# A change to a kernel

A Trainium2 kernel in raw Bass. Each change is traced through the code before it is run; then its result is given, and at the end why.

## The inputs

From the reference program:

~~~python
D_MODEL = 2048
BATCH = 1
SEQ = 256
DEPTH = 1
D_MIX = D_MODEL
D_POOL = D_MIX // 4
D_HYENA = 3 * D_MIX // 8
D_GMLP = D_MIX - D_POOL - D_HYENA
POOL_WINDOWS = (2, 4, 8, 16)
N_POOL_GROUPS = len(POOL_WINDOWS)
POOL_GROUP_DIM = D_POOL // N_POOL_GROUPS
HYENA_GROUP_DIM = 128
N_HYENA_GROUPS = D_HYENA // HYENA_GROUP_DIM
FILTER_BANDS = 16
FILTER_EMB = 1 + 2 * FILTER_BANDS
FILTER_HIDDEN = 64
DECAY_TARGET = 1e-2
FAST_DECAY_PCT = 0.3
SLOW_DECAY_PCT = 1.5
CHUNK = 128
GMLP_HEAD_DIM = 128
N_GMLP_HEADS = D_GMLP // GMLP_HEAD_DIM
D_IN_PROJ = D_POOL + 3 * D_HYENA + 2 * D_GMLP
D_FF = 5632
CONV_WIDTH = 3
RMS_EPS = 1e-6
LN_EPS = 1e-5
N_MIXERS = 4
Q_BLOCK = 128
EPS = 1e-6
FOX_HEADS = 16
FOX_HEAD_DIM = D_MODEL // FOX_HEADS
LRU_WIDTH = 2688
LRU_BLOCKS = 16
LRU_BLOCK_DIM = LRU_WIDTH // LRU_BLOCKS
CONV_WIDTH_2 = 4
LRU_C = 8.0
SB_HEADS = 16
SB_HEAD_DIM = D_MODEL // SB_HEADS
MLSTM_HEADS = 4
MLSTM_QK_DIM = D_MODEL // 2 // MLSTM_HEADS
MLSTM_CHUNK = 64
def setup_inputs(seed=0):
    out = dict(first_inputs(seed))
    for name, value in second_inputs(seed + 1).items():
        if name != "x":
            out[name + "_2"] = value
    return out
def setup_inputs(seed=0):
    import zlib
    import numpy as np
    out = dict(_drawn_inputs(seed))
    spreads = {}
    factors = {'pool_b': 2.668,
     'hy_short_b': 5.814,
     'hy_filt_freq1': 8.0,
     'hy_filt_freq2': 8.0,
     'gm_ln_b': 6.35,
     'ffn_conv_b': 3.434}
    for name, (base, spread) in spreads.items():
        noise = np.random.default_rng([zlib.crc32(name.encode()), seed]).standard_normal(out[name].shape)
        drawn = base * np.exp(spread * noise) if base else spread * noise
        out[name] = __import__('jax').numpy.asarray(drawn.astype(out[name].dtype))
    for name, factor in factors.items():
        out[name] = (out[name] * factor).astype(out[name].dtype)
    return out
~~~

## The kernel

This version passes the check below. Parts that the changes do not touch are left out, as marked.

~~~python
import math
from contextlib import ExitStack
import numpy as np
import concourse.bass as bass
from concourse import mybir
F = mybir.dt.float32
R = mybir.dt.float32r
ALU = mybir.AluOpType
ACT = mybir.ActivationFunctionType
AX = mybir.AxisListType
P = 128
T = 256
# ... lines 13 to 16 left out
HY = 768
NH = 16
# ... lines 19 to 23 left out
LN_EPS = 1e-5
NEG = -1e30
MAGIC = 12582912.0
TWO_PI = (6.28125, 0.0019350051879882812, 3.0199160296e-07)
VW = (D + NH) // 8
# ... lines 29 to 35 stand in the diff
IN_GROUPS = []
for _j in range(3):
    IN_GROUPS += [("x1", _j, 512 + HY + 256 * _j), ("v", _j, 512 + 2 * HY + 256 * _j)]
IN_GROUPS += [("gv", _j, 512 + 3 * HY + HY + 256 * _j) for _j in range(3)]
IN_GROUPS += [("x0", _j, 512 + 256 * _j) for _j in range(3)]
IN_GROUPS += [("pool", _j, 256 * _j) for _j in range(2)]
IN_GROUPS += [("gu", _j, 512 + 3 * HY + 256 * _j) for _j in range(3)]
# ... lines 43 to 86 left out
    FOX_PAIR[_kind, _j] = (4, 5) if (_kind, _j) == ("v", 7) else (0, 1) if (len(FOX_PAIR) - (len(FOX_PAIR) > 2)) % 2 == 0 else (2, 3)
V_ORDER = {7: 0, 0: 1, 1: 2, 2: 3, 3: 4, 4: 5, 5: 6, 6: 7}
ROWS = ((U_OUT, KD, (0, 1, 3, 2)), (U_DOWN, FF // P, (1, 0, 2, 3)), (U_FO, KD, (3, 0, 1, 2)), (U_W2, FF2 // P, (1, 0, 2, 3)))
ROW0 = (0, 16, 60, 76)
BANKS = ((4, 5), (6, 7), (0, 1), (2, 3))
# ... lines 92 to 98 stand in the diff
        def sem(name):
            return ctx.enter_context(nc.semaphore(name))
        raw = [sb(f"raw{i}", [P, UN]) for i in range(RAW)]
        whi = [sb(f"whi{i}", [P, UN], R) for i in range(RING)]
        wlo = [sb(f"wlo{i}", [P, UN], R) for i in range(RING)]
        hh = sb("hh", [P, KD, 2 * T], R)
        hhi, hlo = hh[:, :, 0:T], hh[:, :, T:2 * T]
        X = sb("X", [P, KD, T])
        M = sb("M", [P, 18560])
        cols = sb("cols", [P, NCOL])
        ident = sb("ident", [P, P])
        st = sb("st", [P, 80])
        onesr = sb("ones", [P, P], R)
        ones = onesr[:, :].bitcast(F)
# ... lines 113 to 119 stand in the diff
            if len(shape) == 2:
                v = v.rearrange("p (a b) -> p a b", a=shape[0])
            return v
        def col(name, i, p=P):
            return cols[0:p, COLS[name] + i:COLS[name] + i + 1]
        def piece(q):
            return X[:, 2 * q:2 * q + 2, :].rearrange("p c t -> p (c t)")
        actT = view(0, 4096, 16, T)
        CS = view(4096, 1024)
        Cm = CS[:, 0:512].rearrange("p (m t) -> p m t", m=2)
        Sm = CS[:, 512:1024].rearrange("p (m t) -> p m t", m=2)
        kA = view(5120, 1536, 2, HY)
        kB = view(6656, 1536, 2, HY)
        z = view(8192, 1536, 6, T)
        w3 = M[0:64, 9728:11264]
        decay = view(11264, 768, 2, 384)
        hs = view(12032, 768, 2, 384)
        hd = view(12800, 768, 2, 384)
        zT = view(9728, 1536, 2, HY)
        Pq = view(11264, 1536, 2, HY)
        Qq = view(12800, 1536, 2, HY)
        cx = view(14336, 1024, 4, T)
        tmp = view(15360, 1536, 4, 384)
        pp = view(16896, 1152, 4, 288)
        wpool = view(18048, 512, 4, P)
        fa, fn, fh, fe = (M[0:64, 16896 + 256 * i:17152 + 256 * i] for i in range(4))
        f1 = M[0:64, 17920:18048]
        Xf = X[:, :, :].rearrange("p c t -> p (c t)")
        Xt = Xf.rearrange("p (h f) -> p h f", h=2)
        V = Xf[:, 0:1536].rearrange("p (h c) -> p h c", h=2)
# ... lines 150 to 156 stand in the diff
        fv = view(13312, 512, 2, T)
        gfr = view(16384, D)
# ... lines 159 to 171 stand in the diff
        ytok, g1r = view(4096, 4096, 2, D), view(8192, D)
        mact = view(0, 64 * T, 64, T)
        ytail, g3r = view(0, 4096, 2, D), view(16384, D)
        rstd, rtot = st[:, 10:12], st[:, 30:32]
        mu, sq2, rln = st[:, 12:14], st[:, 14:16], st[:, 32:34]
# ... lines 177 to 180 left out
        acc, sqs = view(14336, 512), [view(512 * q, 512) for q in range(8)]
        SS = [st[:, a:a + 8] for a in (0, 48, 56)] * 2
        DROP = [(view(14848, 512), view(15360, 512))] * 3 + [(view(10496, 512), view(11008, 512)), (view(15360, 512), view(15872, 512)),
                                                             (view(4096, 512), view(4608, 512))]
        r_up, r_a, r_aq, r_b, r_y, r_2, r_4, r_t = (st[:, 64 + 2 * n:66 + 2 * n] for n in range(8))
        s_raw = [sem(f"s_raw{i}") for i in range(RAW)]
        s_hi, s_lo, s_unit = sem("s_hi"), sem("s_lo"), sem("s_unit")
# ... lines 188 to 195 stand in the diff
        s_gainf, s_gain1, s_gain3, s_xt, s_xg, s_yg = (sem(n) for n in ("s_gainf", "s_gain1", "s_gain3", "s_xt", "s_xg", "s_yg"))
        s_fmm, s_sine, s_fa, s_sin, s_f3, s_f3d, s_f4, s_f4e, s_zt, s_zte, s_dft, s_dftd, s_pq, s_idft, s_idftd = (
# ... lines 198 to 208 stand in the diff
        for w, groups in ((A["w_in"], IN_GROUPS), (A["w_out"], OUT_ORDER), (A["ffn_w_up"], UP_GROUPS), (A["ffn_w_down"], range(FF // P)),
                          (A["fox_w_in"], FOX_GROUPS), (A["fox_w_out"], range(KD)), (A["mlp_w1"], W1_GROUPS), (A["mlp_w2"], range(FF2 // P))):
            if isinstance(groups[0], int):
                units += [(w[g * P:(g + 1) * P, :], 1, D) for g in groups]
                continue
            for i in range(2 * len(groups)):
                g, half = (i % 2, i // 2) if i < 4 else (i // 2, i % 2)
                n = VW if groups[g][0] == "v" and w is A["fox_w_in"] else 256
# ... lines 217 to 221 left out
        def row_input(stage, c):
            if stage == 0:
                return (s_pd, c + 1) if c < 4 else (s_idftd, 2 * (c - 4) + 2) if c < 10 else (s_mixd, c - 9)
            return ((s_fact, c + 1), (s_pvt, VALUES_ORDER.index(c) + 1 if c < 16 else 0), (s_m2, c + 1))[stage - 1]
        def hycols(blk):
            return [col("hyw", w * 18 + blk) for w in range(3)], col("hyb", blk)
# ... lines 228 to 239 left out
        def sync(e):
# ... lines 241 to 248 left out
            e.dma_start(X[:, 0:4, :], A["x"][:, 0:4, :]).then_inc(s_x[0], 16)
            load(0)
            e.dma_start(X[:, 4:8, :], A["x"][:, 4:8, :]).then_inc(s_x[1], 16)
            load(1)
            e.dma_start(X[:, 8:12, :], A["x"][:, 8:12, :]).then_inc(s_x[2], 16)
            e.dma_start(X[:, 12:16, :], A["x"][:, 12:16, :]).then_inc(s_x[3], 16)
            for i in range(2, NU):
                load(i)
            for q in range(0, 8, 2):
                j, h = QS[q]
                e.wait_ge(s_fd, q + 1)
                e.dma_start(out[:, h, 512 * j:512 * j + 512], Xt[:, h, 512 * j:512 * j + 512]).then_inc(s_outd, 16)
            e.wait_ge(s_outd, 4 * 16)
            e.wait_ge(s_outp, 4 * 16)
        def gpsimd(e):
            e.memset(ones, 1.0).then_inc(s_ones, 1)
            e.wait_ge(s_raw[1], 16)
            e.dma_start(ident[:, :], A["ident"]).then_inc(s_id, 16)
            for dst, src in ((fe[0:33, :], A["feat"]), (f1, A["filt"]), (w3, A["w3"]), (CS, A["cs"]), (wpool, A["pool_w"])):
                e.dma_start(dst, src).then_inc(s_const, 16)
            e.dma_start(decay, A["decay"][:, :, 0:384]).then_inc(s_decay, 16)
            e.wait_ge(s_sq, 8)
            e.wait_ge(s_lx, 16)
            for dst, src in ((lng, A["gm_ln_g"].partition_broadcast(P)), (lnb, A["gm_ln_b"].partition_broadcast(P)), (wsT, A["gm_w_sT"])):
                e.dma_start(dst, src).then_inc(s_ln, 16)
            e.dma_start(f1s[:, :], A["fscale"]).then_inc(s_fscale, 16)
            e.dma_start(edge[:, :], A["edge"]).then_inc(s_edge, 16)
            e.wait_ge(s_f3d, 9)
            e.dma_start(decay, A["decay"][:, :, 384:768]).then_inc(s_decay, 16)
            for i in range(4):
                m, n = i // 2, i % 2
                s = slice(n * 384, n * 384 + 384)
                e.wait_ge(s_dftd, 4 * i + 2)
                e.tensor_tensor(Pq[:, m, s], Pq[:, m, s], tmp[:, 2 * n, :], ALU.subtract).then_inc(s_pq, 1)
                e.wait_ge(s_dftd, 4 * i + 4)
                e.tensor_tensor(Qq[:, m, s], Qq[:, m, s], tmp[:, 2 * n + 1, :], ALU.add).then_inc(s_pq, 1)
            e.wait_ge(s_f4e, 8)
# ... lines 286 to 292 stand in the diff
            e.wait_ge(s_unit, U_UP)
            e.dma_start(gfr, A["gf_row"].partition_broadcast(P)).then_inc(s_gainf, 16)
            e.wait_ge(s_xg, 8)
# ... lines 296 to 307 stand in the diff
            e.dma_start(g3r, A["g3_row"].partition_broadcast(P)).then_inc(s_gain3, 16)
        def scalar(e):
            done = [0]
            def split(upto):
# ... lines 312 to 319 left out
            def sqrt_table():
                e.activation(st[:, 40:41], ones[:, 0:1], ACT.Sqrt)
            def high(q, gname):
                for c in (2 * q, 2 * q + 1):
                    e.activation(hhi[:, c, :], X[:, c, :], ACT.Copy, scale=col(gname, c)).then_inc(s_hx, 1)
# ... lines 325 to 331 left out
            def turned(stage, j, gname):
                e.wait_ge(s_xt, 4 * stage + j + 1)
                for i in range(4):
                    c = 4 * j + i
                    e.activation(hhi[:, c, :], bank[4 + 2 * (j % 2) + i // 2][:, i % 2 * T:i % 2 * T + T], ACT.Copy,
                                 scale=col(gname, c)).then_inc(s_hx, 1)
# ... lines 338 to 368 left out
            def values(h):
                b = 4 + h % 2 if h < 8 else 4 + h % 4
                e.wait_ge(s_pv, VALUES_ORDER.index(h) + 1)
                e.activation(actT[:, h, :], bank[b][:, 0:T], ACT.Copy).then_inc(s_pvt, 1)
            def side(i):
                for what, n in SIDE.get(i, ()):
# ... lines 375 to 395 left out
                    elif what == "norm_square":
                        e.wait_ge(s_mean, 4)
                        e.wait_ge(s_pq, 8)
                        for m in range(2):
                            e.activation(tmp[:, 0:2, :].rearrange("p a b -> p (a b)"), V[:, m, :], ACT.Square,
                                         accum_out=sq2[:, m:m + 1]).then_inc(s_nsq, 1)
                            e.wait_ge(s_nsq, m + 1)
                    elif what == "norm_root":
                        root(2, rln)
                    elif what == "pool":
                        e.wait_ge(s_unit, U_IN + 2 * (12 + n // 2) + 2)
                        e.wait_ge(s_pad, 4)
                        if n:
                            e.wait_ge(s_pg, (0, 6, 13, 21)[n])
# ... lines 410 to 422 left out
                    elif what == "first_out":
# ... lines 424 to 427 left out
                        e.activation(x, x, ACT.Copy, scale=r_a[:, h:h + 1]).then_inc(s_xout, 1)
                    elif what == "scores":
                        s = Sx[:, n % 4, :]
                        mx, sm = st[:, 22 + 2 * (n % 2):24 + 2 * (n % 2)], st[:, 26 + 2 * (n % 2):28 + 2 * (n % 2)]
                        e.wait_ge(s_scd, 4 * n + 4)
                        e.activation(s[:, 0:P], s[:, 0:P], ACT.Exp, bias=mx[:, 0:1], accum_out=sm[:, 0:1]).then_inc(s_ex, 1)
                        e.activation(s[:, P:384], s[:, P:384], ACT.Exp, bias=mx[:, 1:2], accum_out=sm[:, 1:2]).then_inc(s_ex, 1)
                    elif what == "turn":
                        e.wait_ge(s_tp, n + 1)
                        if 2 <= n < 8:
                            e.wait_ge(s_pv, n - 1)
                        e.activation(PT[:, n % 2 if n < 8 else n - 6, :], bank[6 + n % 2][:, 0:384], ACT.Copy).then_inc(s_pt, 1)
# ... lines 440 to 453 left out
            def rows(stage):
                u0, n, _ = ROWS[stage]
                for k in range(n - 1):
                    split(u0 + k + 2)
                    input_high(stage, k + 3)
# ... lines 459 to 470 left out
            e.dma_start(cols[:, :], A["cols"]).then_inc(s_col, 16)
            e.wait_ge(s_ones, 1)
# ... lines 473 to 486 left out
            for g, (kind, j, _) in enumerate(IN_GROUPS):
# ... lines 488 to 491 left out
                elif kind == "gv":
# ... lines 493 to 495 left out
                    for n in range(2):
                        e.activation(V[:, n, 256 * j:256 * j + 256], bank[b + n][:, 0:T], ACT.Gelu_apprx_tanh, scale=rstd[:, n:n + 1],
                                     accum_out=st[:, 16 + 3 * n + j:17 + 3 * n + j]).then_inc(s_gv, 1)
                elif kind == "gu":
                    e.wait_ge(s_unit, i + 2)
                    for n in range(2):
                        small_terms(b + n, actT[:, 10 + 2 * j + n, :]).then_inc(s_gus, 1)
                    for n in range(2):
                        u = actT[:, 10 + 2 * j + n, :]
                        e.wait_ge(s_ginr, 2 * j + n + 1)
                        e.activation(u, u, ACT.Gelu_apprx_tanh).then_inc(s_gelu, 1)
# ... lines 507 to 516 left out
            e.wait_ge(s_gf, 1)
            rows(1)
            joined(1, "g0")
            for g, (kind, j, _) in enumerate(FOX_GROUPS):
                i, pr = U_FOX + 2 * g, FOX_PAIR[kind, j]
                group(i, ahead=(kind, j) != ("v", 6))
                if kind == "v":
# ... lines 524 to 526 left out
                    for n, b in enumerate(pr):
                        e.activation(vt[:, n, VW * j:VW * j + w], bank[b][:, 0:w], ACT.Copy, scale=rtot[:, n:n + 1]).then_inc(s_v, 1)
                if kind != "v" and (kind, j) != ("q", 0):
                    for kd in ("q", "k") if (kind, j) == ("k", 0) else (kind,):
                        e.wait_ge(s_unit, group_done(U_FOX, 0 if kd != kind else g))
                        for n, b in enumerate(FOX_PAIR[kd, j]):
                            if j >= 2:
                                e.wait_ge(s_sc, 2 * j + n - 3)
                            small_terms(b, qk[:, 4 * (j % 2) + n + (2 if kd == "k" else 0), :]).then_inc(s_qks, 1)
                if kind == "v":
                    if j == 7:
                        e.wait_ge(s_gt, 3)
                        e.activation(lex, lna, ACT.Exp).then_inc(s_ga, 1)
                        e.wait_ge(s_gt, 4)
                        e.activation(lln, lu, ACT.Ln).then_inc(s_ga, 1)
# ... lines 542 to 566 left out
            for q in range(1, 8, 2):
                j, h = QS[q]
                e.wait_ge(s_fd, q + 1)
                e.dma_start(out[:, h, 512 * j:512 * j + 512], Xt[:, h, 512 * j:512 * j + 512]).then_inc(s_outp, 16)
        def vector(e):
            done = [0]
            def split(upto):
                while done[0] <= min(upto, NU - 1):
# ... lines 575 to 577 left out
                    e.tensor_tensor(wlo[i % RING][:, 0:n], raw[i % RAW][:, 0:n], whi[i % RING][:, 0:n].bitcast(F), ALU.subtract).then_inc(s_lo, 1)
                    done[0] += 1
            lows = [0]
            def low(q, gname):
                for c in (2 * q, 2 * q + 1):
                    lows[0] += 1
                    e.wait_ge(s_hx, lows[0])
                    e.scalar_tensor_tensor(hlo[:, c, :], X[:, c, :], col(gname, c), hhi[:, c, :].bitcast(F), ALU.mult, ALU.subtract).then_inc(s_lx, 1)
            def turned(j, gname):
                for i in range(4):
# ... lines 588 to 590 left out
                    e.scalar_tensor_tensor(hlo[:, c, :], bank[4 + 2 * (j % 2) + i // 2][:, i % 2 * T:i % 2 * T + T], col(gname, c),
                                           hhi[:, c, :].bitcast(F), ALU.mult, ALU.subtract).then_inc(s_lx, 1)
            def add_square(n):
# ... lines 594 to 596 left out
                e.tensor_tensor(acc, sqs[0] if n == 1 else acc, sqs[n], ALU.add).then_inc(s_sumd, 1)
            reds = [0]
            def reduced(stage, dst):
                reds[0] += 1
                e.wait_ge(s_ss, 8 * stage + 8)
                e.tensor_reduce(dst, SS[stage].rearrange("p (h j) -> p h j", h=2), AX.X, ALU.add).then_inc(s_red, 1)
# ... lines 603 to 611 left out
            def root(n, sums, scale, eps, dst):
                e.tensor_scalar(dst, sums, scale, eps, ALU.mult, ALU.add).then_inc(s_var, 1)
# ... lines 614 to 619 left out
            def input_low(stage, k):
# ... lines 621 to 627 left out
                e.tensor_tensor(hlo[:, row_slot(stage, k), :], src[:, c, :], hhi[:, row_slot(stage, k), :].bitcast(F), ALU.subtract).then_inc(s_alo, 1)
            def conv(kind, j, pair, done):
# ... lines 630 to 634 left out
                for n in range(2):
                    e.wait_ge(s_cvs, 2 * cg + n + 1)
                    e.tensor_tensor(tiles[n][3], bank[pair + n][:, 0:T], tiles[n][3], ALU.add).then_inc(s_cv0, 1)
# ... lines 638 to 640 left out
                for n, (ws, bias, dst, src) in enumerate(tiles):
                    e.wait_ge(s_cv1, 2 * cg + n + 1)
                    e.scalar_tensor_tensor(dst[:, 1:T], src[:, 0:T - 1], ws[0], dst[:, 1:T], ALU.mult, ALU.add).then_inc(s_cv2, 1)
                for n, (ws, bias, dst, src) in enumerate(tiles):
                    e.wait_ge(s_cv2, 4 * cg + n + 1)
                    e.scalar_tensor_tensor(dst[:, 0:T - 1], src[:, 1:T], ws[2], dst[:, 0:T - 1], ALU.mult, ALU.add).then_inc(s_cv2, 1)
            sines = [0]
            def sine(b, b_col, f_col):
# ... lines 649 to 651 left out
                e.tensor_scalar(fa, bank[b][0:64, 0:T], b_col, f_col, ALU.add, ALU.mult).then_inc(s_sine, 1)
                e.wait_ge(s_sine, at + 1)
                e.tensor_scalar(fn, fa, 1.0 / (2 * math.pi), MAGIC, ALU.mult, ALU.add).then_inc(s_sine, 1)
                e.wait_ge(s_sine, at + 2)
                e.tensor_scalar(fn, fn, -MAGIC, None, ALU.add).then_inc(s_sine, 1)
                for n, c in enumerate(TWO_PI):
                    e.wait_ge(s_sine, at + 3 + n)
                    e.scalar_tensor_tensor(fa, fn, -c, fa, ALU.mult, ALU.add).then_inc(s_sine, 1)
                e.wait_ge(s_sine, at + 6)
                e.tensor_scalar(fa, fa, 3.1415925, -3.1415925, ALU.min, ALU.max).then_inc(s_fa, 1)
            def filter3(n):
                for m in range(2):
# ... lines 664 to 674 left out
                    e.tensor_tensor(tmp[:, m, :], hs[:, m, :], hd[:, m, :], ALU.subtract).then_inc(s_f3d, 1)
                    e.tensor_tensor(tmp[:, 2 + m, :], hs[:, m, :], hd[:, m, :], ALU.add).then_inc(s_f3d, 1)
# ... lines 677 to 686 left out
            def idft(j):
                e.wait_ge(s_idft, j + 1)
                e.wait_ge(s_cv2, 4 * CONV["x0", j // 2] + 4)
                e.scalar_tensor_tensor(z[:, j, :], z[:, j, :], col("skip", j), bank[4 + j % 4][:, 0:T], ALU.mult, ALU.add).then_inc(s_idftd, 1)
                e.wait_ge(s_idftd, 2 * j + 1)
# ... lines 692 to 699 stand in the diff
                a0, cur, nxt, dd = pp[:, 0, :], pp[:, 0, :], pp[:, 1, :], cx[:, g, :]
                e.wait_ge(s_unit, U_IN + 2 * (12 + g // 2) + 2)
                e.wait_ge(s_pad, 4)
                e.wait_ge(s_edge, 16)
                if g:
                    e.wait_ge(s_pg, at)
                e.wait_ge(s_pgs, g + 1)
                e.tensor_tensor(a0[:, c:c + T], bank[g][:, 0:T], a0[:, c:c + T], ALU.add).then_inc(s_pg, 1)
                e.wait_ge(s_pg, at + 1)
                e.tensor_tensor(a0[:, c:c + T], a0[:, c:c + T], rb[:, :], ALU.mult).then_inc(s_pg, 1)
                at += 2
                for n in range(g + 1):
# ... lines 712 to 714 left out
                    e.wait_ge(s_pg, at)
                    e.tensor_tensor(nxt[:, e0:e1], cur[:, e0 + left:e1 + left], cur[:, e0 + right:e1 + right], ALU.add).then_inc(s_pg, 1)
                    at += 1
                    cur, nxt = nxt, pp[:, 2 - n % 2, :]
                e.wait_ge(s_pg, at)
                e.tensor_tensor(cur[:, c:c + 8], cur[:, c:c + 8], edge[:, 16 * g:16 * g + 8], ALU.mult).then_inc(s_pg, 1)
                e.tensor_tensor(cur[:, c + T - 8:c + T], cur[:, c + T - 8:c + T], edge[:, 16 * g + 8:16 * g + 16], ALU.mult).then_inc(s_pg, 1)
                e.wait_ge(s_pg, at + 2)
                e.scalar_tensor_tensor(dd, cur[:, c:c + T], 1.0 / (2 << g), a0[:, c:c + T], ALU.mult, ALU.subtract).then_inc(s_pg, 1)
# ... lines 724 to 738 left out
            def gates(pr):
                e.wait_ge(s_rr, 3)
                e.wait_ge(s_fox, 48)
                for n, b in enumerate(pr):
                    e.wait_ge(s_v, n + 1)
                    e.scalar_tensor_tensor(lfx3[:, n, :], bank[b][:, VW - NH:VW], rtot[:, n:n + 1], fb2[:, n, :], ALU.mult, ALU.add).then_inc(s_gt, 1)
                e.wait_ge(s_gt, 2)
                e.scalar_tensor_tensor(lna, lfx, -1.0, lfx, ALU.mult, ALU.min).then_inc(s_gt, 1)
                e.wait_ge(s_ga, 1)
                e.tensor_scalar(lu, lex, 1.0, None, ALU.add).then_inc(s_gt, 1)
                e.wait_ge(s_gt, 4)
                e.tensor_scalar(lum, lu, -1.0, None, ALU.add).then_inc(s_gt, 1)
                e.tensor_scalar(leq, lu, 1.0, None, ALU.is_equal).then_inc(s_gt, 1)
                e.wait_ge(s_gt, 6)
                e.tensor_tensor(lum, lum, leq, ALU.add).then_inc(s_gt, 1)
                e.wait_ge(s_gt, 7)
                e.reciprocal(lum, lum).then_inc(s_gt, 1)
                e.wait_ge(s_ga, 2)
                e.tensor_tensor(lln, lln, leq, ALU.add).then_inc(s_gt, 1)
                e.wait_ge(s_gt, 9)
                e.tensor_tensor(lln, lln, lex, ALU.mult).then_inc(s_gt, 1)
                e.wait_ge(s_gt, 10)
                e.tensor_tensor(lln, lln, lum, ALU.mult).then_inc(s_gt, 1)
                e.wait_ge(s_gt, 11)
                e.scalar_tensor_tensor(lln, lfx, 0.0, lln, ALU.min, ALU.subtract).then_inc(s_gt, 1)
# ... lines 764 to 775 stand in the diff
            def scores(h):
# ... lines 777 to 789 stand in the diff
            def divide(h):
                s = Sx[:, h % 4, :]
                sm = st[:, 26 + 2 * (h % 2):28 + 2 * (h % 2)]
                e.wait_ge(s_ex, 2 * h + 2)
                e.reciprocal(sm, sm).then_inc(s_dv, 1)
                e.wait_ge(s_dv, 3 * h + 1)
                e.tensor_scalar(s[:, 0:P], s[:, 0:P], sm[:, 0:1], None, ALU.mult).then_inc(s_dv, 1)
                e.tensor_scalar(s[:, P:384], s[:, P:384], sm[:, 1:2], None, ALU.mult).then_inc(s_dv, 1)
            def side(i):
                for what, n in SIDE.get(i, ()):
# ... lines 800 to 825 left out
                    elif what == "norm_mean":
                        e.wait_ge(s_gv, 6)
                        e.tensor_reduce(mu, st[:, 16:22].rearrange("p (h q) -> p h q", h=2), AX.X, ALU.add).then_inc(s_mean, 1)
                        e.wait_ge(s_mean, 1)
                        e.tensor_scalar(mu, mu, -1.0 / HY, None, ALU.mult).then_inc(s_mean, 1)
                        e.wait_ge(s_mean, 2)
                        for m in range(2):
                            e.tensor_scalar(V[:, m, :], V[:, m, :], mu[:, m:m + 1], None, ALU.add).then_inc(s_mean, 1)
                    elif what == "norm_root":
                        e.wait_ge(s_nsq, 2)
                        root(2, sq2, 1.0 / HY, LN_EPS, rln)
                    elif what == "norm_apply":
                        e.wait_ge(s_rcp, 2)
                        e.wait_ge(s_ln, 48)
                        for m in range(2):
                            e.scalar_tensor_tensor(V[:, m, :], V[:, m, :], rln[:, m:m + 1], lng, ALU.mult, ALU.mult).then_inc(s_napp, 1)
                            e.wait_ge(s_napp, 2 * m + 1)
                            e.tensor_tensor(V[:, m, :], V[:, m, :], lnb, ALU.add).then_inc(s_napp, 1)
# ... lines 844 to 847 left out
                    elif what == "pool_mix":
                        e.wait_ge(s_pm, n + 1)
                        e.wait_ge(s_cv2, 36)
                        e.tensor_scalar(actT[:, n, :], bank[4 + n][:, 0:T], col("poolb", n), col("pools", n), ALU.add, ALU.mult).then_inc(s_pd, 1)
# ... lines 852 to 880 left out
            def rows(stage):
                u0, n, _ = ROWS[stage]
                for k in range(n - 1):
                    split(u0 + k + 2)
                    input_low(stage, k + 3)
            def joined(stage, gname):
                def added(q):
# ... lines 888 to 890 left out
                    e.tensor_tensor(x, bank[BANKS[j][h]][:, :], x, ALU.add).then_inc(s_xsum, 1)
# ... lines 892 to 914 left out
            for g, (kind, j, _) in enumerate(IN_GROUPS):
# ... lines 916 to 925 left out
                elif kind == "gu":
                    e.wait_ge(s_unit, i + 2)
                    us = [actT[:, 10 + 2 * j + n, :] for n in range(2)]
                    for n in range(2):
                        e.wait_ge(s_gus, 2 * j + n + 1)
                        e.tensor_tensor(us[n], bank[b + n][:, 0:T], us[n], ALU.add).then_inc(s_gu, 1)
                    for n in range(2):
                        e.wait_ge(s_gu, 2 * j + n + 1)
# ... lines 934 to 951 left out
            e.tensor_tensor(g0c, g0c, gfc, ALU.mult).then_inc(s_gf, 1)
            e.wait_ge(s_gf, 1)
            rows(1)
            joined(1, "g0")
            def out_of_psum(kind, j, done):
# ... lines 957 to 959 left out
                for n, b in enumerate(FOX_PAIR[kind, j]):
                    e.wait_ge(s_qks, at + n + 1)
                    e.tensor_tensor(tiles[n], bank[b][:, 0:T], tiles[n], ALU.add).then_inc(s_qk0, 1)
                for n in range(2):
                    e.wait_ge(s_qk0, at + n + 1)
                    e.scalar_tensor_tensor(tiles[n], tiles[n], P ** -0.5 if kind == "q" else 1.0, rb[:, :], ALU.mult, ALU.mult).then_inc(s_qk, 1)
# ... lines 966 to 981 left out
            def behind_attention(q):
# ... lines 983 to 985 left out
                e.scalar_tensor_tensor(x, ytok[:, h, 512 * j:512 * j + 512], r_y[:, h:h + 1], x, ALU.mult, ALU.add).then_inc(s_xres, 1)
            e.wait_ge(s_gain1, 16)
            e.wait_ge(s_xout, 8)
# ... lines 989 to 1004 left out
            for g in range(len(W1_GROUPS)):
                group(U_W1 + 2 * g, ahead=g != len(W1_GROUPS) - 1)
                for k in (2 * g, 2 * g + 1):
                    e.wait_ge(s_ms, k + 1)
                    e.tensor_tensor(mact[:, k, :], bank[2 * (g % 3) + k % 2][:, 0:T], mact[:, k, :], ALU.add).then_inc(s_relu, 1)
# ... lines 1010 to 1024 left out
            for q, (j, h) in enumerate(QS):
                x = Xt[:, h, 512 * j:512 * j + 512]
                e.wait_ge(s_yg, 8 + q + 1)
                e.scalar_tensor_tensor(x, ytail[:, h, 512 * j:512 * j + 512], r_t[:, h:h + 1], x, ALU.mult, ALU.add).then_inc(s_fd, 1)
        def tensor(e):
# ... lines 1030 to 1039 left out
            def spread(n):
                e.wait_ge(s_dg, 2 * n)
                e.matmul(bank[7][:, 0:T], ones, dg[:, :, :].rearrange("p h t -> p (h t)"), start=True, stop=True).then_inc(s_bc, 1)
# ... lines 1043 to 1045 left out
            def values(h):
# ... lines 1047 to 1049 left out
                e.wait_ge(s_pt, h + 1)
                e.wait_ge(s_v, 10 if h < 8 else 12 if h < 10 else 14 if h in (10, 11, 15) else 16)
                if h >= 12:
                    e.wait_ge(s_pvt, VALUES_ORDER.index(h - 4) + 1)
                e.matmul(bank[b][:, 0:P], vt[:, 0, c], p[:, 0:P], start=True, stop=True)
                e.matmul(bank[b][:, P:T], vt[:, 0, c], p[:, P:T], start=True, stop=False)
# ... lines 1056 to 1088 stand in the diff
                        e.wait_ge(s_ones, 1)
                        e.wait_ge(s_sumd, 7)
                        e.matmul(bank[7][:, 0:T], ones, acc[:, 0:T], start=True, stop=False)
                        e.matmul(bank[7][:, 0:T], ones, acc[:, T:2 * T], start=False, stop=True).then_inc(s_tot, 1)
                    elif what == "up_r_out":
# ... lines 1094 to 1150 left out
                    elif what == "pool_mix":
                        e.wait_ge(s_pg, (6, 13, 21, 30)[n])
                        e.wait_ge(s_idftd, 2 * (4, 5, 2, 3)[n] + 1)
                        e.matmul(bank[4 + n][:, 0:T], wpool[:, n, :], cx[:, n, :], start=True, stop=True).then_inc(s_pm, 1)
                    elif what == "mix":
                        mix(n)
                    elif what == "sums":
                        e.wait_ge(s_gt, 12)
                        for h in range(2):
                            e.matmul(bank[5][0:16, 0:T], ln3[:, h, :], tri[:, h, :], start=(h == 0), stop=(h == 1)).then_inc(s_cum, 1)
                        for o in range(2):
                            for h in range(2):
                                e.matmul(bank[4][:, 32 * o:32 * o + NH], tri[:, h, o * P:o * P + P], ln3[:, h, :],
                                         start=(h == 0), stop=(h == 1)).then_inc(s_cum, 1)
                    elif what == "scores":
                        scores(n)
                    elif what == "turn":
                        e.wait_ge(s_dv, 3 * n + 3)
                        if n >= 2:
                            e.wait_ge(s_pt, n - 1)
                        for i in range(3):
                            t = e.transpose(bank[6 + n % 2][:, i * P:i * P + P], Sx[:, n % 4, i * P:i * P + P], ident[:, :])
                        t.then_inc(s_tp, 1)
# ... lines 1174 to 1207 left out
            def rows(stage, free):
                u0, n, order = ROWS[stage]
                for k in range(n):
                    u, s = u0 + k, row_slot(stage, k)
                    wh, wl = whi[u % RING], wlo[u % RING]
                    e.wait_ge(s_hi, u + 1)
                    e.wait_ge(s_alo, ROW0[stage] + k + 1)
                    if k < n - 1:
                        for j in order if k == 0 else range(4):
                            for h, b in enumerate(BANKS[j]):
                                if k == 0 and free[b]:
                                    e.wait_ge(*free[b])
                                e.matmul(bank[b][:, :], hhi[:, s, h * P:h * P + P], wh[:, 512 * j:512 * j + 512], start=k == 0, stop=False)
                                e.matmul(bank[b][:, :], hlo[:, s, h * P:h * P + P], wh[:, 512 * j:512 * j + 512], start=False, stop=False)
                        e.wait_ge(s_lo, u + 1)
                        for j in range(4):
                            for h, b in enumerate(BANKS[j]):
                                t = e.matmul(bank[b][:, :], hhi[:, s, h * P:h * P + P], wl[:, 512 * j:512 * j + 512], start=False, stop=False)
                        t.then_inc(s_unit, 1)
                        continue
                    e.wait_ge(s_lo, u + 1)
                    for j in range(4):
                        c = slice(512 * j, 512 * j + 512)
                        for h, b in enumerate(BANKS[j]):
                            o, tok = bank[b][:, :], slice(h * P, h * P + P)
                            e.matmul(o, hhi[:, s, tok], wh[:, c], start=False, stop=False)
                            e.matmul(o, hlo[:, s, tok], wh[:, c], start=False, stop=False)
                            e.matmul(o, hhi[:, s, tok], wl[:, c], start=False, stop=True).then_inc(s_unit if (j, h) == (3, 1) else s_row, 1)
                        if stage < 2 and j >= 2:
                            turn(stage, j - 2)
            def in_free(g, n):
                if g < 2:
                    return None
                kind, j, _ = IN_GROUPS[g - 2]
                if kind in ("x1", "v", "x0"):
                    return s_cv0, 2 * CONV[kind, j] + n + 1
                if kind == "gv":
                    return s_gv, 2 * j + n + 1
                if kind == "gu":
                    return s_gu, 2 * j + n + 1
                return s_pg, (0, 6, 13, 21)[2 * j + n] + 1
            for u, g, half in groups(U_IN, len(IN_GROUPS)):
                b = 2 * (g % 2)
# ... lines 1251 to 1257 stand in the diff
                return ((s_xsum, 5 + n), (s_xsum, 7 + n), (s_lx, 28))[g]
            for u, g, half in groups(U_UP, len(UP_GROUPS)):
                b = 2 * (g % 3)
                unit(u, half, (b, b + 1), [up_free(g, n) for n in range(2)], "w", 16 if g == 0 else None)
                if u == U_UP:
# ... lines 1263 to 1265 left out
            rows(1, [up_free(n_up + 1, 0), up_free(n_up + 1, 1), up_free(n_up + 2, 0), up_free(n_up + 2, 1), up_free(n_up, 0), up_free(n_up, 1),
                     None, (s_rb, 1)])
            def fox_free(g, n):
# ... lines 1269 to 1273 left out
                return (s_v, 2 * V_ORDER[j] + n + 1) if kind == "v" else (s_qk0, 4 * j + (2 if kind == "k" else 0) + n + 1)
# ... lines 1275 to 1305 left out
def shape_constants():
# ... lines 1307 to 1315 left out
    def rows(m):
        return m.reshape(2, P, -1).transpose(1, 0, 2)
# ... lines 1318 to 1321 left out
    for g, win in enumerate((2, 4, 8, 16)):
# ... lines 1323 to 1325 left out
        edge[g] = np.concatenate([ratio[:8], ratio[-8:]])
    p = np.arange(P)
    mask = np.zeros((P, T), np.float32)
    mask[:, P:][p[None, :] > p[:, None]] = NEG
    return {
        "feat": np.ascontiguousarray(feat.T),
        "decay": np.ascontiguousarray(rows(decay)),
        "cs": cs,
        "fscale": np.ascontiguousarray(fscale.reshape(2, P).T.astype(np.float32)),
        "edge": np.ascontiguousarray(np.broadcast_to(edge.reshape(1, -1), (P, 64))),
        "ident": np.eye(P, dtype=np.float32),
        "tri": np.ascontiguousarray(rows((n[:, None] <= n[None, :]).astype(np.float32))),
        "mask": mask,
    }
def kernel(**inputs):
    import concourse.bacc as bacc
    from concourse.bass_utils import run_bass_kernel_spmd
    g = {k: np.asarray(v) for k, v in inputs.items()}
# ... lines 1344 to 1358 stand in the diff
    fw = g["fox_w_in_2"][0]
    arrays = {
        "x": g["x"][0].T.reshape(KD, P, T).transpose(1, 0, 2), "xt": g["x"][0].reshape(2, P, D).transpose(1, 0, 2),
# ... lines 1362 to 1368 stand in the diff
        "fox_w_out": g["fox_w_out_2"][0], "mlp_w1": g["mlp_w1_2"][0], "mlp_w2": g["mlp_w2_2"][0],
    }
    arrays.update(shape_constants())
    nc = bacc.Bacc("TRN2", target_bir_lowering=False, num_devices=1)
    feeds, aps = {}, {}
    for name, a in arrays.items():
# ... lines 1375 to 1380 stand in the diff
~~~

## The check

Each version is built for the chip and then run in the instruction-level simulator with its race detector on. The run must end, and the outputs must be finite and agree with the reference within bounds. A version can fail by a data race, a semaphore race, a deadlock, NaN or inf, wrong values, a read of memory that it has not written, or a refusal by the build. The simulator fills memory that was never written with NaN and refuses most reads of bytes that still belong to an earlier tile.

## Change 1, to the kernel above

~~~diff
--- before.py
+++ after.py
@@ -29,7 +29,7 @@
 COLS = {}
 _at = 0
 for _name, _n in (("mix", 16), ("ffn", 16), ("g0", 16), ("g2", 16), ("hyw", 54), ("hyb", 18), ("skip", 6),
-                  ("poolb", 4), ("pools", 4), ("ffw", 264), ("ffb", 88), ("gf", 16), ("sel", 16), ("filt", 4)):
+                  ("poolb", 4), ("pools", 4), ("ffw", 264), ("ffb", 88), ("gf", 16), ("filt", 4)):
     COLS[_name] = _at
     _at += _n
 NCOL = _at
@@ -92,7 +92,7 @@
 QS = [(j, h) for j in range(4) for h in range(2)]
 def row_slot(stage, k):
     return (k - ROWS[stage][1]) % 16
-def two_block_program(nc, A, out):
+def two_block_program(nc, A, out, cum):
     with ExitStack() as ctx:
         def sb(name, shape, dt=F):
             return ctx.enter_context(nc.sbuf_tensor(name, shape, dt))
@@ -113,7 +113,6 @@
         rb = sb("rb", [P, T])
         f1s = sb("f1s", [P, 2])
         edge = sb("edge", [P, 64])
-        nck = sb("nck", [64, 2, T], R)
         bank = [ctx.enter_context(nc.psum_tensor(f"bank{i}", [P, 512], F)) for i in range(8)]
         def view(a, n, *shape):
             v = M[:, a:a + n]
@@ -150,7 +149,8 @@
         lng = Xf[:, 1536:2304]
         lnb = Xf[:, 2304:3072]
         wsT = Xf[:, 3072:3840].rearrange("p (e q) -> p e q", e=6)
-        bs6 = M[0:1, 5120:5888]
+        bsb = view(5120, HY)
+        mb = view(5888, 512, 2, T)
         fact = view(0, 44 * T, 44, T)
         fs = [view(11264 + 256 * i, 256) for i in range(4)]
         fg = view(12288, 1024, 4, T)
@@ -159,13 +159,13 @@
         dg = view(14336, T, 2, P)
         vt = view(4096, 4096, 2, D)
         qk = view(8192, 2048, 8, T)
-        cs2 = M[0:64, 10240:10496]
         Sx = view(10496, 1536, 4, 384)
         PT = view(12032, 3840, 10, 384)
         tri = view(16384, 512, 2, T)
         msk = view(16896, 256)
         lf = view(17152, 256)
         cT = M[0:16, 17408:17664]
+        cbs = view(17728, 768, 2, 384)
         ctok = view(17664, 2 * NH)
         fb2t = view(17664 + 2 * NH, 2 * NH)
         fb2 = fb2t.rearrange("p (h c) -> p h c", h=2)
@@ -188,8 +188,9 @@
         s_x = [sem(f"s_x{q}") for q in range(4)]
         s_col, s_id, s_const, s_decay, s_fscale, s_edge, s_ln, s_bs, s_again, s_fox = (
             sem(n) for n in ("s_col", "s_id", "s_const", "s_decay", "s_fscale", "s_edge", "s_ln", "s_bs", "s_again", "s_fox"))
-        s_outd, s_outp = sem("s_outd"), sem("s_outp")
-        s_ones, s_pad, s_zero = sem("s_ones"), sem("s_pad"), sem("s_zero")
+        s_outd, s_outp, s_cdram = sem("s_outd"), sem("s_outp"), sem("s_cdram")
+        s_cb = [sem(f"s_cb{n}") for n in range(4)]
+        s_ones, s_pad = sem("s_ones"), sem("s_pad")
         s_hx, s_lx, s_sq, s_sumd, s_tot = (sem(n) for n in ("s_hx", "s_lx", "s_sq", "s_sumd", "s_tot"))
         s_var, s_root, s_rcp, s_ttr, s_bytok = (sem(n) for n in ("s_var", "s_root", "s_rcp", "s_ttr", "s_bytok"))
         s_ss, s_red, s_rr, s_dg, s_bc, s_rb = (sem(n) for n in ("s_ss", "s_red", "s_rr", "s_dg", "s_bc", "s_rb"))
@@ -198,11 +199,11 @@
             sem(n) for n in ("s_fmm", "s_sine", "s_fa", "s_sin", "s_f3", "s_f3d", "s_f4", "s_f4e", "s_zt", "s_zte", "s_dft", "s_dftd", "s_pq", "s_idft", "s_idftd"))
         s_cvs, s_gus, s_pgs, s_qks, s_ms, s_ginr, s_relu = (sem(n) for n in ("s_cvs", "s_gus", "s_pgs", "s_qks", "s_ms", "s_ginr", "s_relu"))
         s_cv0, s_cvr, s_cv1, s_cv2, s_z, s_silu, s_fact = (sem(n) for n in ("s_cv0", "s_cvr", "s_cv1", "s_cv2", "s_z", "s_silu", "s_fact"))
-        s_gv, s_mean, s_nsq, s_napp, s_mix, s_mixd, s_gu, s_gelu, s_pg, s_pm, s_pd = (
-            sem(n) for n in ("s_gv", "s_mean", "s_nsq", "s_napp", "s_mix", "s_mixd", "s_gu", "s_gelu", "s_pg", "s_pm", "s_pd"))
+        s_gv, s_mean, s_nsq, s_napp, s_mix, s_mixb, s_mixd, s_gu, s_gelu, s_pg, s_pm, s_pd = (
+            sem(n) for n in ("s_gv", "s_mean", "s_nsq", "s_napp", "s_mix", "s_mixb", "s_mixd", "s_gu", "s_gelu", "s_pg", "s_pm", "s_pd"))
         s_ahi, s_alo, s_row, s_xsum = (sem(n) for n in ("s_ahi", "s_alo", "s_row", "s_xsum"))
-        s_gf, s_xout, s_v, s_gt, s_ga, s_cum, s_cumd, s_qk0, s_qk, s_nck, s_sc, s_scd, s_ex, s_dv, s_tp, s_pt, s_pv, s_pvt = (
-            sem(n) for n in ("s_gf", "s_xout", "s_v", "s_gt", "s_ga", "s_cum", "s_cumd", "s_qk0", "s_qk", "s_nck", "s_sc",
+        s_gf, s_xout, s_v, s_gt, s_ga, s_cum, s_cumd, s_qk0, s_qk, s_cbm, s_sc, s_scd, s_ex, s_dv, s_tp, s_pt, s_pv, s_pvt = (
+            sem(n) for n in ("s_gf", "s_xout", "s_v", "s_gt", "s_ga", "s_cum", "s_cumd", "s_qk0", "s_qk", "s_cbm", "s_sc",
                              "s_scd", "s_ex", "s_dv", "s_tp", "s_pt", "s_pv", "s_pvt"))
         s_xres, s_m2, s_fd = (sem(n) for n in ("s_xres", "s_m2", "s_fd"))
         units = []
@@ -286,7 +287,7 @@
             e.wait_ge(s_pq, 8)
             for i in range(4):
                 e.memset(pp[:, i, :], 0.0).then_inc(s_pad, 1)
-            e.dma_start(bs6, A["gm_b_s"]).then_inc(s_bs, 16)
+            e.dma_start(bsb, A["gm_b_row"].partition_broadcast(P)).then_inc(s_bs, 16)
             e.wait_ge(s_mix, 6)
             e.wait_ge(s_napp, 4)
             e.dma_start(Xt, A["xt"]).then_inc(s_again, 16)
@@ -296,12 +297,21 @@
             e.wait_ge(s_unit, U_FOX + 4)
             for dst, src in ((tri, A["tri"]), (msk, A["mask"]), (fb2t, A["fox_b2"])):
                 e.dma_start(dst, src).then_inc(s_fox, 16)
-            e.memset(cs2, 0.0).then_inc(s_zero, 1)
-            e.wait_ge(s_cumd, 5)
+            e.wait_ge(s_cumd, 1)
+            e.dma_start(cum[:, :], cT).then_inc(s_cdram, 16)
+            e.wait_ge(s_cdram, 16)
+            for n in range(4):
+                e.dma_start(actT[:, 4 * n:4 * n + 4, :].rearrange("p h t -> p (h t)"),
+                            cum[4 * n:4 * n + 4, :].rearrange("h t -> (h t)").partition_broadcast(P)).then_inc(s_cb[n], 16)
+            e.wait_ge(s_fox, 48)
             for h in range(NH):
+                b = cbs[:, h % 2, :]
+                if h % 4 == 0:
+                    e.wait_ge(s_cb[h // 4], 16)
                 if h >= 2:
-                    e.wait_ge(s_sc, h - 1)
-                e.tensor_scalar(nck[:, h % 2, :], cs2, col("sel", h, 64), None, ALU.mult).then_inc(s_nck, 1)
+                    e.wait_ge(s_scd, 4 * (h - 2) + 2)
+                e.tensor_tensor(b[:, 0:P], actT[:, h, 0:P], msk[:, P:T], ALU.add).then_inc(s_cbm, 1)
+                e.tensor_tensor(b[:, P:384], actT[:, h, :], msk, ALU.add).then_inc(s_cbm, 1)
             e.wait_ge(s_sc, NH)
             e.dma_start(g1r, A["g1_row"].partition_broadcast(P)).then_inc(s_gain1, 16)
             e.wait_ge(s_pvt, NH)
@@ -692,8 +702,14 @@
                 e.tensor_tensor(actT[:, 4 + j, :], actT[:, 4 + j, :], z[:, j, :], ALU.mult).then_inc(s_idftd, 1)
             def mix(j):
                 e.wait_ge(s_mix, j + 1)
+                e.wait_ge(s_bs, 16)
+                if j >= 2:
+                    e.wait_ge(s_mixd, j - 1)
+                e.tensor_tensor(mb[:, j % 2, :].rearrange("p (n q) -> p n q", n=2), bank[4 + j % 4][:, 0:T].rearrange("p (n q) -> p n q", n=2),
+                                bsb[:, j * P:j * P + P].unsqueeze(1).to_broadcast([P, 2, P]), ALU.add).then_inc(s_mixb, 1)
+                e.wait_ge(s_mixb, j + 1)
                 e.wait_ge(s_gelu, j + 1)
-                e.tensor_tensor(actT[:, 10 + j, :], bank[4 + j % 4][:, 0:T], actT[:, 10 + j, :], ALU.mult).then_inc(s_mixd, 1)
+                e.tensor_tensor(actT[:, 10 + j, :], mb[:, j % 2, :], actT[:, 10 + j, :], ALU.mult).then_inc(s_mixd, 1)
             pooled = [0]
             def pool_group(g):
                 c, at = 16, pooled[0]
@@ -764,12 +780,6 @@
             def sums():
                 e.wait_ge(s_cum, 2)
                 e.tensor_scalar(cT, bank[5][0:16, 0:T], -1.0, None, ALU.mult).then_inc(s_cumd, 1)
-                e.wait_ge(s_cumd, 1)
-                e.tensor_copy(nck[0:16, 0, :], cT).then_inc(s_cumd, 1)
-                e.wait_ge(s_cumd, 2)
-                e.wait_ge(s_zero, 1)
-                e.tensor_copy(cs2[0:16, :], nck[0:16, 0, :].bitcast(F)).then_inc(s_cumd, 1)
-                e.tensor_tensor(cs2[32:48, :], cT, nck[0:16, 0, :].bitcast(F), ALU.subtract).then_inc(s_cumd, 1)
                 e.wait_ge(s_cum, 6)
                 e.tensor_copy(ctok.rearrange("p (h c) -> p h c", h=2),
                               bank[4][:, 0:64].rearrange("p (h c) -> p h c", h=2)[:, :, 0:NH]).then_inc(s_cumd, 1)
@@ -777,13 +787,15 @@
                 s, b = Sx[:, h % 4, :], 4 + h % 2
                 mx = st[:, 22 + 2 * (h % 2):24 + 2 * (h % 2)]
                 e.wait_ge(s_sc, h + 1)
-                e.wait_ge(s_cumd, 5)
+                e.wait_ge(s_cumd, 2)
+                e.wait_ge(s_cbm, 2 * h + 2)
+                cb = cbs[:, h % 2, :]
                 if h >= 4:
                     e.wait_ge(s_tp, h - 3)
                 if h >= 2:
                     e.wait_ge(s_ex, 2 * h - 2)
-                e.scalar_tensor_tensor(s[:, 0:P], bank[b][:, 0:P], ctok[:, h:h + 1], msk[:, P:T], ALU.add, ALU.add).then_inc(s_scd, 1)
-                e.scalar_tensor_tensor(s[:, P:384], bank[b][:, P:384], ctok[:, NH + h:NH + h + 1], msk, ALU.add, ALU.add).then_inc(s_scd, 1)
+                e.scalar_tensor_tensor(s[:, 0:P], bank[b][:, 0:P], ctok[:, h:h + 1], cb[:, 0:P], ALU.add, ALU.add).then_inc(s_scd, 1)
+                e.scalar_tensor_tensor(s[:, P:384], bank[b][:, P:384], ctok[:, NH + h:NH + h + 1], cb[:, P:384], ALU.add, ALU.add).then_inc(s_scd, 1)
                 e.wait_ge(s_scd, 4 * h + 2)
                 e.tensor_reduce(mx[:, 0:1], s[:, 0:P], AX.X, ALU.max, negate=True).then_inc(s_scd, 1)
                 e.tensor_reduce(mx[:, 1:2], s[:, P:384], AX.X, ALU.max, negate=True).then_inc(s_scd, 1)
@@ -1056,33 +1068,25 @@
                 e.matmul(bank[b][:, P:T], vt[:, 1, c], p[:, T:384], start=False, stop=True).then_inc(s_pv, 1)
             def mix(j):
                 b = 4 + j % 4
-                e.wait_ge(*((s_pd, j + 1) if j < 4 else (s_mixd, j - 3)))
+                e.wait_ge(*((s_pd, j + 1) if j < 4 else (s_mixb, j - 3)))
                 if j == 0:
                     e.wait_ge(s_napp, 4)
                     e.wait_ge(s_ln, 48)
-                    e.wait_ge(s_bs, 16)
                 for n in range(2):
-                    o = bank[b][:, n * P:n * P + P]
-                    e.matmul(o, V[:, n, j * P:j * P + P], wsT[:, j, :], start=True, stop=False)
-                    t = e.matmul(o, ones[0:1, :], bs6[0:1, j * P:j * P + P], start=False, stop=True)
-                    if n:
-                        t.then_inc(s_mix, 1)
+                    t = e.matmul(bank[b][:, n * P:n * P + P], V[:, n, j * P:j * P + P], wsT[:, j, :], start=True, stop=True)
+                t.then_inc(s_mix, 1)
             def scores(h):
                 sl, b = 4 * ((h // 2) % 2) + h % 2, 4 + h % 2
                 qT, kT = qk[:, sl, :], qk[:, sl + 2, :]
                 e.wait_ge(s_qk, 4 * (h // 2) + 3 + h % 2)
-                e.wait_ge(s_nck, h + 1)
                 if 2 <= h < 10:
                     e.wait_ge(s_pvt, h - 1)
                 elif h >= 10:
                     e.wait_ge(s_scd, 4 * (h - 2) + 2)
                 for i in range(2):
                     w = P * (i + 1)
-                    o = bank[b][:, P * i:P * i + w]
-                    e.matmul(o, qT[:, i * P:i * P + P], kT[:, 0:w], start=True, stop=False)
-                    t = e.matmul(o, onesr[0:64, :], nck[:, h % 2, 0:w], start=False, stop=True)
-                    if i:
-                        t.then_inc(s_sc, 1)
+                    t = e.matmul(bank[b][:, P * i:P * i + w], qT[:, i * P:i * P + P], kT[:, 0:w], start=True, stop=True)
+                t.then_inc(s_sc, 1)
             def side(i):
                 for what, n in SIDE.get(i, ()):
                     if what == "total":
@@ -1251,7 +1255,7 @@
                 unit(u, half, (b, b + 1), [in_free(g, n) for n in range(2)], "h" if IN_GROUPS[g][0] == "gv" else "w", 0 if g == 0 else None)
             for j in LAST_MIX:
                 mix(j)
-            rows(0, [in_free(18, 0), in_free(18, 1), in_free(17, 0), in_free(17, 1), (s_mixd, 5), (s_mixd, 6), (s_mixd, 3), (s_mixd, 4)])
+            rows(0, [in_free(18, 0), in_free(18, 1), in_free(17, 0), in_free(17, 1), (s_mixb, 5), (s_mixb, 6), (s_mixb, 3), (s_mixb, 4)])
             def up_free(g, n):
                 if g >= 3:
                     return s_cv0, 2 * CONV[UP_GROUPS[g - 3][0:2]] + n + 1
@@ -1344,15 +1348,13 @@
     def cols(a):
         return np.asarray(a).reshape(-1, P).T
     ng = g["norm_g_2"][0]
-    sel = np.zeros((P, NH), np.float32)
-    sel[0:NH] = sel[32:32 + NH] = np.eye(NH)
     rows64 = np.zeros((P, 4), np.float32)
     for i, name in enumerate(("b1", "freq1", "b2", "freq2")):
         rows64[0:64, i] = g["hy_filt_" + name][0]
     packed = np.concatenate([
         cols(g["norm_mix"][0]), cols(g["norm_ffn"][0]), cols(ng[0]), cols(ng[2]), cols(g["hy_short_w"][0]), cols(g["hy_short_b"][0]),
         cols(g["hy_skip"][0]), cols(g["pool_b"][0]), cols(g["pool_scale"][0]), cols(g["ffn_conv_w"][0]), cols(g["ffn_conv_b"][0]),
-        cols(g["norm_final"]), sel, rows64], axis=1)
+        cols(g["norm_final"]), rows64], axis=1)
     filt = np.zeros((64, 128), np.float32)
     filt[0:33, 0:64] = g["hy_filt_w1"][0]
     filt[:, 64:128] = g["hy_filt_w2"][0]
@@ -1362,7 +1364,7 @@
         "gf_row": g["norm_final"], "g1_row": ng[1], "g3_row": ng[3], "cols": packed, "filt": filt, "w3": g["hy_filt_w3"][0],
         "pool_w": g["pool_w"][0].transpose(1, 0, 2),
         "gm_ln_g": g["gm_ln_g"][0], "gm_ln_b": g["gm_ln_b"][0],
-        "gm_w_sT": g["gm_w_s"][0].transpose(2, 0, 1), "gm_b_s": g["gm_b_s"][0].reshape(1, -1),
+        "gm_w_sT": g["gm_w_s"][0].transpose(2, 0, 1), "gm_b_row": g["gm_b_s"][0].reshape(-1),
         "w_in": g["w_in"][0], "w_out": g["w_out"][0], "ffn_w_up": g["ffn_w_up"][0], "ffn_w_down": g["ffn_w_down"][0],
         "fox_w_in": fw,
         "fox_b2": np.broadcast_to(np.concatenate([g["fox_b_f_2"][0]] * 2)[None, :], (P, 2 * NH)),
@@ -1375,6 +1377,7 @@
         feeds["in_" + name] = np.ascontiguousarray(a)
         aps[name] = nc.dram_tensor("in_" + name, a.shape, mybir.dt.from_np(a.dtype), kind="ExternalInput").ap()
     out = nc.dram_tensor("out_0", (P, 2, D), F, kind="ExternalOutput").ap()
-    two_block_program(nc, aps, out)
+    cum = nc.dram_tensor("cum", (NH, T), F, kind="Internal").ap()
+    two_block_program(nc, aps, out, cum)
     r = run_bass_kernel_spmd(nc, [feeds], core_ids=[0])
     return np.ascontiguousarray(r.results[0]["out_0"].transpose(1, 0, 2).reshape(T, D))[None]
~~~

### Trace

1. Hunks in order.
- `COLS` loses `sel`, and so does `packed`.
- A DRAM tensor `cum` (16, 256) is passed in.
- `nck` (2 KiB) is dropped.
- `bs6` becomes `bsb` at M 5120..5888, and `mb` is new at 5888..6400.
- `cs2` is dropped, and `cbs` is new at 17728..18496.
- `s_zero` and `s_nck` go. `s_cdram`, `s_cb[0..3]`, `s_mixb` and `s_cbm` arrive.
- Pool: a broadcast bias load, then `cT` to DRAM, four broadcasts into `actT`, and 32 adds into `cbs`.
- DVE: `mix` adds the bias itself, `sums` shrinks, and `scores` adds `cb`.
- PE: `mix` and `scores` lose their second matmul and the waits on `s_bs` and `s_nck`. The `s_mixd` bank waits become `s_mixb`.
- Host: `gm_b_row` is 1-D.

2. Column table. `COLS` now ends gf 16, filt 4, and `packed` ends `cols(g["norm_final"]), rows64`. The order agrees and `NCOL` follows. The only printed reader of `sel` was the Pool `tensor_scalar`, which is gone.

3. Space. `ctok` is 17664..17696, `fb2t` is 17696..17728 and `cbs` starts at 17728. It ends at 18496, below 18560. SBUF shrinks by `nck`. Seven semaphores are added and two removed.

4. Earlier tenants of 17728..18496 are `fe` (17664..17920), `f1` (17920..18048), `pp` (to 18048), `wpool` (18048..18560), and `gfr` (16384..18432). The Pool waits `s_xg` 8, then loads `tri` over `gfr` in the passing code, so `gfr` is dead by then. The `cbs` writes come still later. The later tenant `g3r` loads after `s_pvt` reaches NH. That count needs every PV, hence every turn, every exp and every DVE read of `cbs`. The overlap holds. The small log views (`lna`, `lex` and others) have unprinted definitions, though `lf` holds 256 columns, enough for eight 32-column pieces.

5. `bsb` and `mb` lie in `kA` (5120..6656). Pool issues the `bsb` DMA after `s_pq` 8. The last `s_pq` follows `s_dftd` 16, so the products reading `kA` have completed. DVE writes `mb` only after `s_bs` 16, so it is ordered the same way. `fact` covers the place in the FFN. Its inputs come after `rows(0)`, which consumes `s_mixd`, and each `s_mixd` is the read of `mb`.

6. Mix by hand.
- j=0: PE waits `s_pd` 1, writes two halves of bank 4, and the second half increments `s_mix`. DVE waits `s_mix` 1, writes mb[0], `s_mixb` 1, waits for that and `s_gelu` 1, then multiplies, `s_mixd` 1.
- j=2: mb[0] is reused after `s_mixd` 1, the read of j=0.
- j=5: PE writes bank 5 after `s_mixb` 2, which is j=1's PSUM read. DVE waits `s_mixd` 4, the read of j=3.

Two `start=True` writes in one bank clear only bits, not data, and each half is a finished group. For `rows(0)`, bank 4 was last read by j=4 (`s_mixb` 5), bank 5 by j=5 (6), bank 6 by j=2 (3) and bank 7 by j=3 (4). All four tuples match.

7. Bias value. The removed matmul put b[q] on every partition of output column q. `bsb[:, j*P:j*P+P]` repeated over n gives the same [P, 2, P] addition. One operand is PSUM and one is SBUF, both legal on DVE, and `gm_b_row` has 768 elements.

8. `s_cumd` now takes 1 (`cT`) and 2 (`ctok`). Pool waits 1, DVE waits 2. DVE is strict FIFO, so value 1 can only mean `cT`. No printed wait for 5 remains.

9. DRAM bounce. Pool writes `cum`, waits `s_cdram` 16, then issues the reads. The Trainium skill's DMA page requires exactly this wait on the first DMA's full increment. Each broadcast has its own semaphore, and h = 0, 4, 8, 12 wait for it. `cum` rows are heads, the same as the partitions of `cT`, so actT[:, h, :] holds -cum of head h on every partition.

10. Is `actT` (M 0..4096) free? Its tenant was `fact`, read by the FFN down rows. `s_cumd` 1 lies behind `s_cum` 2, the gates and fox group v 7, all after `rows(1)`. On the other end, `values(h)` writes actT[h] after PV of h, which needs turn h, exp h and DVE `scores(h)`. That last waits `s_cbm` 2h+2, the completion of both Pool reads. Closed for any `VALUES_ORDER`.

11. `cbs` rotation. h=0 and 1 go free. h=2 waits `s_scd` 2, both additions of head 0. h=9 waits 30 = 4*7+2. h=15 waits 54, head 13. DVE `scores(15)` waits `s_cbm` 32, the final count. Pool waits only on older heads, so no cycle forms. `msk` is read after `s_fox` 48, all three loads. Pool operands are all SBUF.

12. Values. For the first query tile, b[0:P] = -cum[0:128] plus the triangular half. For the second, b[P:384] = -cum[0:256] plus the whole mask. The DVE then adds PSUM and `ctok`. That is the former sum in another order, in fp32 without the hi/lo split.

13. Which ordering went with `s_nck`? Formerly PE `scores(0)` waited `s_nck` 1, itself behind `s_cumd` 5, so the DVE reads of banks 4 and 5 in `sums` had ended. Now for h=0 it waits only `s_qk` 3, and for h=1 `s_qk` 4. Bank 4 is read by the `ctok` copy and bank 5 by the `cT` op. Could `scores(0)` write bank 4 during the copy? `FOX_PAIR` makes v 7 the third group, so q 0 and k 0 precede it and their `s_qk` may rise before `sums`. These waits alone do not establish the order.

14. What else may order it: each fox unit on PE between `sums` and `scores(0)` needs weight parts that DVE makes (`s_lo`). DVE executes `side` in program order, so a split issued after its `sums` and needed by PE before `scores(0)` closes the gap. That rests on how far `split` runs ahead and on the distance between the entries in `SIDE`, both left out. From h=2 on, `s_pvt` h-1 implies DVE `scores(0)`, which comes after `sums`. Only heads 0 and 1 are open.

15. Weighing. Bounce, rotation, bank waits and arithmetic all close. The riskiest new access is the PE write of bank 4 by `scores(0)` against the `ctok` copy. No printed line closes it. The split weights of intervening units probably do, since PE must stream fox units that DVE prepares after `sums`. The forecast is a pass, with a data race on bank 4 or 5 as the main alternative.

Verdict before the run: it passes the check (chance of passing: 69 in 100).

### Result

The version failed with a data race.

~~~text
PsumBankConflict: PSUM bank conflict (core 0): PE WRITE(bank4) and the earlier DVE READ(bank4) both use PSUM bank 4, partitions 0-31, and nothing orders them: the earlier instruction is DVE instruction #982 and engine PE is only synchronized with DVE instructions through #980.
Prior Instruction I-5931 : DVE TensorCopy wait:S[s_cum]>=6 out=[dt.float32@M_set+17664:[[18560, 128], [1, 32]]] in=[dt.float32@bank4_set:[[512, 128], [32, 2], [1, 16]]]  update:S[s_cumd]++1
Current Instruction I-14158 :  PE Matmult wait:S[s_qk]>=3 out=[dt.float32@bank4_set:[[512, 128], [1, 128]]] in=[dt.float32@M_set+8704:[[18560, 128], [1, 128]], dt.float32@M_set+8192:[[18560, 128], [1, 128]]] start_tensor_calc=True stop_tensor_calc=True tile_size=(128, 128) tile_position=(0, 0) 
~~~

## Trying a fix

Step 13 found this. The message's DVE #982 is the `ctok` copy waiting `s_cum` 6; the PE matmul holds only `s_qk` 3, and PE knows DVE through #980. Removing `s_nck` lost `s_cumd` 5. `scores` needs `s_cumd` 2, which covers both banks.

~~~diff
--- before.py
+++ after.py
@@ -1080,4 +1080,5 @@
                 qT, kT = qk[:, sl, :], qk[:, sl + 2, :]
                 e.wait_ge(s_qk, 4 * (h // 2) + 3 + h % 2)
+                e.wait_ge(s_cumd, 2)
                 if 2 <= h < 10:
                     e.wait_ge(s_pvt, h - 1)
~~~

Both DVE reads in `sums` increment `s_cumd`, so count 2 puts them before either head's first write to bank 4 or 5. No cycle should form: the passing kernel already held `scores(0)` behind the same `ctok` copy through `s_nck`, and `sums` needs only `s_cum`. No space is added. The remaining risk is a second fault hidden in the DRAM bounce or in the reuse of `actT` and `cbs`, where some tenants are left out. Chance of passing: 85 in 100.

The patched version passed the check.

The run confirms that `e.wait_ge(s_cumd, 2)` in `scores` closes the reported conflict and brings no fault that the check finds; the patched version was not run on a chip. The patch cures the fault. For later heads the wait adds no order, since PE has already passed it in program order. What is given up is the overlap of PE's first `scores` with the two reads in `sums`.

## Why change 1 failed

The PSUM page of the Trainium skill decides: accesses by two engines to one bank and quadrant need a semaphore. Before the change, Pool's wait for `s_cumd` supplied it, passed on to PE through `s_nck`. On a chip, an overlap raises `PSUM_COLLISION` and can corrupt the read; a write that lands first replaces the sums. Harm is possible whenever the copy runs late (not run).

The trace in hindsight. Step 14 went wrong. Step 13 had found the exact pair and had said that "These waits alone do not establish the order". Step 14 then let "a split issued after its `sums` and needed by PE before `scores(0)`" close it, and step 15 turned that into "probably do". No such split was quoted, and a split made ahead of its use need not follow the copy.

Step 8 checked who still waits for `s_cumd`, but not who had waited through it. In the printed lines after the change, only DVE and Pool wait on what `sums` raises, and PE has no wait behind either before its first two heads. The fox groups after v 7 take banks 0 to 3 by `FOX_PAIR`, so their bank waits are not on the readers of banks 4 and 5, and the message shows that no wait PE had passed, printed or left out, lay behind the copy.

The patched version passed with this one order restored, so the other suspicions that the trace closed met no contradiction in the check.

To carry over. When a removed producer takes its semaphore wait with it, list every earlier access that the wait ordered, directly or transitively, before a later conflicting one, PSUM bank reads included, and find what still orders each: a remaining wait or explicit drain, a chain of these, or an order that the hardware guarantees. Weight-split traffic that merely tends to come later is not such an order.
